# A change to a kernel

A Trainium2 kernel in Tile. Each change is traced through the code before it is run; then its result is given, and at the end why.

## The inputs

From the reference program:

~~~python
D_MODEL = 1024
BATCH = 1
SEQ = 512
DEPTH = 2
GRID_W = 64
CTX_LEN = 256
EPS = 1e-6
N_Q_HEADS = 8
N_KV_HEADS = 2
HEAD_DIM = 64
Q_PER_KV = N_Q_HEADS // N_KV_HEADS
ATTN_WIDTH = N_Q_HEADS * HEAD_DIM
KV_WIDTH = N_KV_HEADS * HEAD_DIM
Q_BLOCK = 128
ROPE_THETA = 10000.0
POOL_WINDOWS = (2, 4, 8, 16)
POOL_GROUP = 128
POOL_WIDTH = POOL_GROUP * len(POOL_WINDOWS)
SG_GROUPS = 4
SG_GROUP_WIDTH = 128
SG_CHUNK = 128
SG_WIDTH = SG_GROUPS * SG_GROUP_WIDTH
CONV_WIDTH = 512
CONV_K = 3
EVEN_IN = ATTN_WIDTH + 2 * KV_WIDTH + POOL_WIDTH
ODD_IN = 2 * SG_WIDTH + 3 * CONV_WIDTH
MIX_WIDTH = ATTN_WIDTH + POOL_WIDTH
N_GROUPS = 4
EXPERTS_PER_GROUP = 4
N_EXPERTS = N_GROUPS * EXPERTS_PER_GROUP
TOP_K = 2
D_EXPERT = 256
kernel_name = 'hybrid_diffusion_attn_pool_sgmlp_conv_hmoe'
~~~

The reference program's inputs, by name, type and shape:

~~~text
x: float32 [1, 512, 1024]
c: float32 [1, 1024]
ctx: float32 [1, 256, 1024]
c_ctx: float32 [1024]
mod_w: float32 [2, 1024, 6144]
mod_b: float32 [2, 6144]
norm1_g: float32 [2, 1024]
norm2_g: float32 [2, 1024]
even_w_in: float32 [1, 1024, 1280]
q_gain: float32 [1, 64]
k_gain: float32 [1, 64]
pool_w: float32 [1, 4, 128, 128]
pool_scale: float32 [1, 512]
even_w_out: float32 [1, 1024, 1024]
odd_w_in: float32 [1, 1024, 2560]
sg_gain: float32 [1, 4, 128]
sg_w: float32 [1, 4, 128, 128]
sg_b: float32 [1, 4, 128]
conv_w: float32 [1, 3, 1, 512]
odd_w_out: float32 [1, 1024, 1024]
router_g_w: float32 [2, 1024, 4]
router_g_b: float32 [2, 4]
router_e_w: float32 [2, 1024, 16]
router_e_b: float32 [2, 16]
w_gate: float32 [2, 16, 1024, 256]
w_up: float32 [2, 16, 1024, 256]
w_down: float32 [2, 16, 256, 1024]
~~~

## The kernel

This version passes the check below. Parts that the changes do not touch are left out, as marked.

~~~python
from contextlib import ExitStack
import numpy as np
import concourse.bass as bass
import concourse.bacc as bacc
import concourse.tile as tile
from concourse import mybir
from concourse.bass_utils import run_bass_kernel_spmd
F32 = mybir.dt.float32
F32R = mybir.dt.float32r
BF16 = mybir.dt.bfloat16
I32 = mybir.dt.int32
AF = mybir.ActivationFunctionType
ALU = mybir.AluOpType
AX = mybir.AxisListType
PSUM = bass.MemoryType.PSUM
ENG = mybir.EngineType
D = 1024
SEQ = 512
CTX = 256
NT = SEQ // 128
KT = D // 128
NH = 8
HD = 64
NKEY = CTX + SEQ
NKC = NKEY // 128
NE = 16
DE = 256
CAP = 128
# ... lines 29 to 35 stand in the diff
        out[name] = (o, n)
        o += n
    return out, o
C_COLS, C_N = _layout([("ident", 128), ("jsel", 4), ("jrow", 4), ("iota", 129), ("tri", 128), ("pcol", 1),
                       ("rc", 256), ("rs", 256), ("inv", 64), ("xid", NX), ("p2", 64)])
C_FIRST = 136
V_COLS, V_N = _layout([("c", 16), ("n1", 16), ("psc", 4), ("sgg", 4), ("cw", 12),
                       ("qg", 64), ("qgs", 64), ("kg", 64), ("kgs", 64), ("rb", 40),
                       ("bsh", 16), ("bsc", 16)])
def shape_constants():
    a = np.zeros((128, C_N), np.float32)
    def put(name, v):
        o, n = C_COLS[name]
# ... lines 49 to 55 stand in the diff
    pos = np.arange(SEQ)
    rows = (pos // 64).astype(np.float32)[:, None] * inv
    cols = (pos % 64).astype(np.float32)[:, None] * inv
    rc = np.concatenate([np.cos(rows), np.cos(rows), np.cos(cols), np.cos(cols)], 1).astype(np.float32)
    rs = np.concatenate([-np.sin(rows), np.sin(rows), -np.sin(cols), np.sin(cols)], 1).astype(np.float32)
    put("rc", rc.reshape(NT, 128, 64).transpose(1, 0, 2).reshape(128, 256))
# ... lines 62 to 64 left out
    for g, w in enumerate(WINS):
        lo = np.clip(t - w // 2, 0, SEQ)
# ... lines 67 to 72 left out
    js = np.zeros((128, 2, 2), np.float32)
# ... lines 74 to 84 left out
    def put(name, v):
        o, n = V_COLS[name]
        a[:, o:o + n] = v
# ... lines 88 to 102 left out
def lay_out(i):
# ... lines 104 to 124 left out
    out["woe"] = dense(f["even_w_out"][0], 0, D, 512, 4)
    out["wodd"] = dense(f["odd_w_in"][0], 0, 2560, 512, 4)
    out["woo"] = dense(f["odd_w_out"][0], 0, D, 512, 4)
    out["poolw"] = f["pool_w"][0].transpose(1, 0, 2).reshape(128, 512)
    out["sgw"] = f["sg_w"][0].transpose(2, 0, 1).reshape(128, 512)
    out["sgb"] = np.broadcast_to(f["sg_b"].reshape(1, 512), (128, 512))
# ... lines 131 to 138 stand in the diff
CUT, SQ, G2Q = (0, 640), (1,), 1
WE, WR, WS = (32, 20), (0, 0, 20), (12, 24)
RAW1, RAW2, RAW3 = 4, 6, 1
# ... lines 142 to 149 stand in the diff
FLY, FLY0 = 2, 15
AH, G2, G3 = 3, 2, 4
PL = SEQ + 16
class Builder:
    def __init__(self, tc, ins, out):
        self.tc, self.nc, self.i, self.out = tc, tc.nc, ins, out
# ... lines 156 to 161 left out
    def C(self, name, lo=0, hi=None):
        o, n = C_COLS[name]
        if o < C_FIRST:
            return self.cst0[:, o + lo:o + (n if hi is None else hi)]
        o -= C_FIRST
        return self.cst[:, o + lo:o + (n if hi is None else hi)]
    def V(self, name, lo=0, hi=None):
        o, n = V_COLS[name]
        return self.vec[:, o + lo:o + (n if hi is None else hi)]
    def pool(self, es, name, bufs=1, **kw):
        return es.enter_context(self.tc.tile_pool(name=name, bufs=bufs, reuse_waits="tile", **kw))
# ... lines 173 to 212 left out
    def raw(self, src, pool=None):
        t = (pool or self.rawp).tile([128, 2048], F32, name="raw")
        self.last_load = self.nc.sync.dma_start(t, src).ins
        return t
    def raw_any(self, src):
# ... lines 218 to 228 left out
        if len(self.flight) > FLY and self.nraw > FLY0:
            self.tc.add_manual_dep(self.last_load, self.flight[-1 - FLY].name,
                                   mybir.DependencyInfo(mybir.DependencyClass.Sync, mybir.DependencyReason.DATA),
                                   reason="few loads in flight")
        if GATE <= self.nraw <= RAW1 + RAW2 + RAW3 + 2:
            self.tc.add_manual_dep(self.last_load, self.gather[1].name,
# ... lines 235 to 237 left out
    def split(self, src):
        nc = self.nc
        hi = self.wsp.tile([128, 1024], F32R, name="wh")
        lo = self.wsp.tile([128, 1024], F32R, name="wl")
        self.last_hi = nc.scalar.copy(hi, src).ins
        nc.vector.tensor_tensor(lo, src, hi.bitcast(F32), op=ALU.subtract)
        return hi, lo
    def split_to(self, hi, lo, src):
        nc = self.nc
        nc.scalar.copy(hi, src)
        nc.vector.tensor_tensor(lo, src, hi.bitcast(F32), op=ALU.subtract)
# ... lines 249 to 264 left out
    def in_turn(self):
        prev = []
        def link(ins):
            if prev:
                self.tc.add_manual_dep(ins, prev[-1].name,
# ... lines 270 to 273 left out
    def in_turn_with(self, ins, before):
        self.tc.add_manual_dep(ins, before.name,
                               mybir.DependencyInfo(mybir.DependencyClass.NoSync, mybir.DependencyReason.DATA),
                               reason="in turn")
    def rsqrt(self, out, ss, n):
        for ins in self.rsqrt_steps(out, ss, n):
            pass
        return ins
    def setup(self):
# ... lines 283 to 291 left out
        self.ident = self.C("ident")
        self.ones_b = k.tile([128, 128], BF16, name="ones_b")
        nc.vector.memset(self.ones_b, 1.0)
        self.tri_b = k.tile([128, 128], BF16, name="tri_b")
        self.sc = k.tile([128, 16], F32, name="silu_c")
        nc.scalar.activation(self.sc, self.V("c"), AF.Silu)
        self.ada = self.adap.tile([128, 512], F32, name="ada")
        nc.vector.memset(self.ada, 0.0)
        self.rw = k.tile([128, 2, KT * 20], F32, name="rw")
        self.s1 = [k.tile([128, KT, 2], F32, name=f"s1_{l}") for l in range(2)]
# ... lines 302 to 310 stand in the diff
        self.bc = {}
    def table(self, func):
        t = self.sm.tile([128, 1], F32, name="tbl", bufs=1)
        self.nc.scalar.activation(t, self.ident[:, 0:1], func)
    def warm(self, n, after=None, sync=False, out=None):
        kind = mybir.DependencyClass.Sync if sync else mybir.DependencyClass.NoSync
        for _ in range(n):
            m = self.nc.tensor.matmul(self.ada if out is None else out, self.ones_b, self.ones_b[:, None, :].to_broadcast([128, 4, 128]),
                                      start=True, stop=True).ins
            if after is not None:
                self.tc.add_manual_dep(m, after.name, mybir.DependencyInfo(kind, mybir.DependencyReason.DATA),
                                       reason="clock")
                after = None
# ... lines 324 to 353 left out
    def ahead(self, loads, n=2):
# ... lines 355 to 396 left out
        ps = self.ada[:, 32:52]
        for kt in range(KT):
            nc.tensor.matmul(ps, col[:, kt // 4, kt % 4:kt % 4 + 1].to_broadcast([128, 128]), rw[:, kt // 4, kt % 4],
                             start=(kt == 0), stop=(kt == KT - 1))
        nc.vector.tensor_tensor(self.cb[l], ps, self.V("rb", 20 * l, 20 * l + 20), op=ALU.add)
# ... lines 402 to 405 left out
        def load(G, hf, kp):
            src = self.i["modw"][l, G, 2 * kp:2 * kp + 2, :, hf * 1024:(hf + 1) * 1024]
            return self.raw(src.rearrange("k p n -> p k n")).rearrange("p (k n) -> p k n", k=2)
# ... lines 409 to 411 left out
                nc.tensor.matmul(self.ada[r:r + 1], self.C("iota", 1, 2), acc[:, j * 512:(j + 1) * 512],
                                 start=True, stop=True, tile_position=(0, r))
# ... lines 414 to 425 left out
                acc = self.ad.tile([128, 1024], F32, name="acc", bufs=2)
# ... lines 427 to 437 left out
        for _ in range(LAG):
# ... lines 439 to 441 left out
    def back_end(self, l, G, n2=None):
# ... lines 443 to 450 left out
        nc.gpsimd.dma_start(self.rowd[l, G - 1], row.rearrange("(j r) n -> j r n", r=32)[:, 0])
        self.router_parts(l, row, 2 if G == 1 else 0)
    def bcasts(self, eng=None):
        for nm in ("g1", "s2", "sh2"):
# ... lines 455 to 461 stand in the diff
    def row_ss(self, s, pool, nm="junk", bufs=1):
        ss = self.sm.tile([128, 1], F32, name="ss", bufs=4)
        junk = pool.tile([128, D], BF16, name=nm, bufs=bufs)
        self.last_sq = self.nc.scalar.activation(junk, s, AF.Square, accum_out=ss).ins
        return ss
    def row_rstd(self, s, pool, nm="junk", bufs=1):
# ... lines 468 to 476 left out
        for _ in range(4):
# ... lines 478 to 487 left out
    def mod_T(self, xns, l, m, hi, lo, kt, ps, tmp, act=False, after=None):
# ... lines 489 to 502 left out
    def chunk(self, w, c, nk):
        per = nk // 2
        h, l = self.split(w[:, c * 1024:(c + 1) * 1024])
        h, l = (v.rearrange("p (k n) -> p k n", k=per) for v in (h, l))
        return [(c * per + k, h[:, k], l[:, k]) for k in range(per)]
# ... lines 508 to 510 left out
    def mm3(self, out, ah, al, bh, bl, start, stop):
        t = self.nc.tensor
        t.matmul(out, ah, bh, start=start, stop=False, skip_group_check=True)
        t.matmul(out, ah, bl, start=False, stop=False, skip_group_check=True)
        t.matmul(out, al, bh, start=False, stop=stop, skip_group_check=True)
    def dense_tok(self, raws, aT, pp, toks=range(NT)):
        outs = {t: pp.tile([128, 512], F32, name="acc", bufs=self.nacc) for t in toks}
# ... lines 518 to 527 left out
        outs = [pp.tile([128, 512], F32, name="acc", bufs=self.nacc) for _ in range(4)]
# ... lines 529 to 546 left out
    def even_mixer(self):
        nc, tc, i = self.nc, self.tc, self.i
        with ExitStack() as es:
# ... lines 550 to 555 left out
            with ExitStack() as e1:
# ... lines 557 to 562 left out
                qs = [pp.tile([128, 512], F32, name="acc", bufs=4) for _ in range(NT)]
                with ExitStack() as e2:
                    X = self.pool(e2, "ev_x")
                    cx = X.tile([128, 2, D], F32, name="cx")
                    wkv = X.tile([128, 2048], F32, name="wkv")
                    with ExitStack() as e3:
# ... lines 569 to 571 left out
                        wq = [self.raw(i["wq"][0, 0])]
                        m += [self.front_load(0, f) for f in range(1, 4)]
                        wq.append(self.raw(i["wq"][0, 1]))
                        nc.sync.dma_start(cx, i["ctx"].rearrange("(t p) d -> p t d", p=128))
                        self.late_loads()
                        xns = self.normed([self.h[:, t] for t in range(NT)], N)
                        with tc.issue_after(self.last_sq):
# ... lines 579 to 585 stand in the diff
                                self.mm3(out[t] if isinstance(out, list) else out[:, t], xh[:, kt, sl], xl[:, kt, sl], h, l,
                                         start(t), kt == KT - 1)
# ... lines 588 to 591 left out
                        def T(f):
                            for kt in (2 * f, 2 * f + 1):
                                self.mod_T(xns, 0, 0, xh, xl, kt, pp.tile([128, 512], F32, name="tr"), N,
                                           after=self.last_hi if kt == 0 else None)
# ... lines 596 to 622 left out
                    ps = [pp.tile([128, 512], F32, name="acc", bufs=4) for _ in range(4)]
# ... lines 624 to 671 left out
                            pt = self.rawp.tile([128, 2048], F32, name="raw")
# ... lines 673 to 759 left out
                sp = pp.tile([128, 1024], F32, name="sp", bufs=2)
# ... lines 761 to 766 left out
                st["last"] = nc.vector.tensor_reduce(mx, sp[:, :NKEY], axis=AX.X, op=ALU.max).ins
# ... lines 768 to 782 left out
                    tp = pp.tile([128, 512], F32, name="tp", bufs=2)[:, :384].rearrange("p (c n) -> p c n", c=3)
# ... lines 784 to 788 left out
            def values(h, tt):
                kv = h // 4
                ph, pl = st.pop(("p", h, tt))
                po = pp.tile([128, 512], F32, name="po")
                for c in range(NKC):
                    nc.tensor.matmul(po[:, :256], vst[:, c, kv], ph[:, c], start=(c == 0), stop=False)
                    nc.tensor.matmul(po[:, :256], vst[:, c, kv], pl[:, c], start=False, stop=(c == NKC - 1))
                os = S.tile([128, 256], F32, name="os")
                nc.scalar.copy(os, po[:, :256])
                ri = self.sm.tile([128, 2], F32, name="ri", bufs=4)
                nc.vector.reciprocal(ri, st.pop(("sm", h, tt)))
                ov = po[:, 256:256 + 2 * HD].rearrange("p (t d) -> p t d", t=2)
                for t2 in range(2):
                    nc.tensor.matmul(ov[:, t2], os[:, t2 * 128:(t2 + 1) * 128], self.C("p2"), start=True, stop=True)
                if h % 2 == 0:
                    st["otm"] = S.tile([128, 2, 2, HD], F32, name="otm")
                otm = st["otm"]
                nc.vector.tensor_tensor(otm[:, :, h % 2], ov, ri[:, :, None].to_broadcast([128, 2, HD]), op=ALU.mult)
                if h % 2:
                    p3 = pp.tile([128, 512], F32, name="po")[:, :256]
                    for t2 in range(2):
                        nc.tensor.transpose(p3[:, t2 * 128:(t2 + 1) * 128], otm[:, t2].rearrange("p a d -> p (a d)"), self.ident)
                    ts = slice(tt * 256, (tt + 1) * 256)
                    self.split_to(self.mixhead[:, 0, h // 2, ts], self.mixhead[:, 1, h // 2, ts], p3)
# ... lines 813 to 852 left out
        ps = pp.tile([128, 512], F32, name="po")
# ... lines 854 to 938 left out
        t = self.opp.tile([128, 1024], F32, name="sp", bufs=2)
        return [t[:, 0:512], t[:, 512:1024]]
    def op_load(self, wname, half):
        ws = {c: self.raw(self.i[wname][half, c]) for c in (1, 0)}
        return [lambda c=c, c2=c2: [(4 * c + k, h, lo) for k, h, lo in self.chunk(ws[c], c2, 4)] for c, c2 in self.ORDER]
    def op_proj(self, outs, ch, toks, kfirst, klast):
        for kt, h, lo in ch:
            m = (self.mixhead if kt < 4 else self.mixpool)[:, :, kt % 4]
            for t in toks:
                sl = slice(t * 128, (t + 1) * 128)
                self.mm3(outs[t], m[:, 0, sl], m[:, 1, sl], h, lo, kt == kfirst, kt == klast)
    def op_begin(self, wname):
        self.y0 = self.op_acc() + self.op_acc()
        self.opw = self.op_load(wname, 0)
        self.op_proj(self.y0, self.opw[0](), range(NT), 4, 3)
# ... lines 954 to 967 stand in the diff
            self.op_begin(wname)
        with ExitStack() as es:
            S = self.pool(es, f"op{l}")
# ... lines 971 to 975 left out
            def logits(src, half, dst):
                ps = pp.tile([128, 512], F32, name="tp", bufs=2).rearrange("p (k n) -> p k n", k=4)
# ... lines 978 to 981 left out
                def products():
                    for k4 in range(4):
                        kt = 4 * half + k4
                        m = nc.tensor.matmul(dst, tT[:, k4], rw[:, kt], start=False, stop=(kt == KT - 1),
                                             skip_group_check=True)
                    return m.ins
                return products
            def scaled(t, half):
                cs = slice(half * 512, (half + 1) * 512)
                if not half:
                    us[t] = S.tile([128, D], F32, name="u", bufs=3)
                return nc.vector.tensor_tensor(us[t][:, cs], self.h[:, t, cs], self.bc["s2"][:, cs], op=ALU.mult).ins
            def update(y, t, half):
                cs = slice(half * 512, (half + 1) * 512)
                z = S.tile([128, 512], F32, name="yo", bufs=2)
                nc.vector.tensor_tensor(z, y, self.bc["g1"][:, cs], op=ALU.mult)
                (nc.gpsimd if half == 0 else nc.vector).tensor_tensor(self.h[:, t, cs], self.h[:, t, cs], z, op=ALU.add)
                last = scaled(t, half) if half or t < 2 else None
                junk = S.tile([128, 512], BF16, name="junk")
                nc.scalar.activation(junk, self.h[:, t, cs], AF.Square, accum_out=ssq[:, half, t:t + 1])
                if half:
                    nc.scalar.dma_start(accv[t], self.h[:, t])
                return last
# ... lines 1005 to 1065 left out
            rb = {}
            for t in (2, 3):
                for ch in late:
                    proj(yb, ch, (t,), 2, 5)
                if t == 2:
                    last = update(yb[t], t, 1)
# ... lines 1072 to 1081 left out
            with tc.issue_after(last_rs):
                for t in (2, 3):
                    lgs(t, rb[t])
    def moe(self, l):
        nc = self.nc
        with ExitStack() as es:
# ... lines 1088 to 1101 stand in the diff
        nc = self.nc
        v = nc.vector
        T3 = lambda nm: R.tile([128, NT, 4], F32, name=nm)
        T2 = lambda nm: R.tile([128, NT], F32, name=nm)
        T4 = lambda nm, dt=F32: R.tile([128, NT, 4, 4], dt, name=nm)
# ... lines 1107 to 1113 stand in the diff
            n = 4 - d
            last = 5 * (n - 1) + 1
            v.tensor_tensor(bt[:, :, d:d + last:5], e[:, :, d:4], e[:, :, 0:n], op=ALU.is_gt)
            v.tensor_tensor(bt[:, :, 4 * d:4 * d + last:5], e[:, :, 0:n], e[:, :, d:4], op=ALU.is_ge)
        rk = R.tile([128, NT, 5, 4], F32, name="rk")
        v.tensor_reduce(rk.rearrange("p t g e -> p (t g) e"), bt.rearrange("p a (i j) -> p a i j", j=4), axis=AX.X, op=ALU.add)
# ... lines 1120 to 1125 left out
        A = f(Ab)
        pos = pp.tile([128, 512], F32, name="hp")[:, :(NT + 1) * NE].rearrange("p (t e) -> p t e", e=NE)
        for t in range(NT + 1):
            for s in range(t):
                m = nc.tensor.matmul(pos[:, t], self.ones_b, A[:, s], start=(s == 0), stop=(t == NT and s == NT - 1))
# ... lines 1131 to 1137 stand in the diff
        yield pa, rec, cnt
        g = self.lg[:, :, 0:4]
        ev = self.lg[:, :, 4:20].rearrange("p t (g e) -> p t g e", g=4)
        v.scalar_tensor_tensor(E1, re, 0.0, gb, op0=ALU.is_equal, op1=ALU.mult)
        v.scalar_tensor_tensor(E2, re, 1.0, gb, op0=ALU.is_equal, op1=ALU.mult)
        gmx, eg = T2("gmx"), T3("eg")
        v.tensor_reduce(gmx, g, axis=AX.X, op=ALU.max)
# ... lines 1145 to 1156 left out
        v.tensor_reduce(gs, eg, axis=AX.X, op=ALU.add)
        w1, w2, den, Wt, tmpw = T2("w1"), T2("w2"), T2("den"), T4("Wt"), T4("tmpw")
        v.scalar_tensor_tensor(den, ex, 1.0, gs, op0=ALU.add, op1=ALU.mult)
        v.reciprocal(w1, den)
        v.tensor_tensor(w2, w1, ex, op=ALU.mult)
        v.tensor_tensor(f(Wt), f(E1), bE(w1), op=ALU.mult)
# ... lines 1163 to 1173 stand in the diff
        cnt = tb["cnt"]
        nb = R.tile([128, NE], F32, name="nb")
        tmp = R.tile([128, NE], F32, name="nbt")
        v.tensor_scalar(nb, cnt, 128.0, None, op0=ALU.is_gt)
        for th in (256.0, 384.0):
            v.tensor_scalar(tmp, cnt, th, None, op0=ALU.is_gt)
            v.tensor_tensor(nb, nb, tmp, op=ALU.add)
        cs = R.tile([128, 2, 9 + NE], F32, name="cs")
# ... lines 1182 to 1194 left out
        v.tensor_tensor(off, xid, cb[:, None, 0:NE].to_broadcast([128, NX, NE]), op=ALU.subtract)
        v.tensor_scalar(off, off, -128.0, -128.0, op0=ALU.mult, op1=ALU.add)
        xe = R.tile([128, NX], F32, name="xe")
        v.tensor_tensor(selt, selx, self.C("iota", 0, NE)[:, None, :].to_broadcast([128, NX, NE]), op=ALU.mult)
        v.tensor_reduce(xe, selt, axis=AX.X, op=ALU.add)
# ... lines 1200 to 1217 stand in the diff
        with self.nc.allow_low_precision(reason="integers"):
# ... lines 1219 to 1228 stand in the diff
        rt = self.route(R, pp)
# ... lines 1230 to 1392 stand in the diff
        px = R.tile([128, NT, NE], F32, name="px")
        v.tensor_tensor(px, tb["pa"], tb["off"][:, x, None, :].to_broadcast([128, NT, NE]), op=ALU.add)
        v.tensor_tensor(px, px, tb["selx"][:, x, None, :].to_broadcast([128, NT, NE]), op=ALU.mult)
# ... lines 1396 to 1413 stand in the diff
            m, o = (256.0, l * NE * 256 + c * 128) if c < 2 else (128.0, l * NE * 128)
            v.scalar_tensor_tensor(wi[:, c:c + 1], tb["xe"][:, x:x + 1], m, pc, op0=ALU.mult, op1=ALU.add)
            v.tensor_scalar(wi[:, c:c + 1], wi[:, c:c + 1], float(o), None, op0=ALU.add)
        wii = R.tile([128, 3], I32, name="wii" + tag)
        v.tensor_copy(wii, wi)
        def load():
            ws = []
            for c in range(3):
                t = self.raw2.tile([128, 2048], F32, name="raw")
                src = self.i["wgu"] if c < 2 else self.i["wdn"]
                nc.gpsimd.indirect_dma_start(out=t, out_offset=None, in_=src,
                                             in_offset=bass.IndirectOffsetOnAxis(ap=wii[:, c:c + 1], axis=0),
# ... lines 1426 to 1432 stand in the diff
            tb["nx"][0:1, 0:1], engines=list(mybir.ALL_ENGINES), min_val=0, max_val=NX,
            skip_runtime_bounds_check_because="the number of further blocks")
# ... lines 1435 to 1447 stand in the diff
    arrays = lay_out(inputs)
    nc = bacc.Bacc("TRN2", target_bir_lowering=False, num_devices=1)
    ins = {n: nc.dram_tensor(n, arrays[n].shape, mybir.dt.from_np(arrays[n].dtype), kind="ExternalInput").ap()
           for n in NAMES}
    out = nc.dram_tensor("out", (SEQ, D), F32, kind="ExternalOutput").ap()
# ... lines 1453 to 1456 left out
~~~

## The check

Each version is built for the chip and then run in the instruction-level simulator with its race detector on. The run must end, and the outputs must be finite and agree with the reference within bounds. A version can fail by a data race, a semaphore race, a deadlock, NaN or inf, wrong values, a read of memory that it has not written, or a refusal by the build. The simulator fills memory that was never written with NaN and refuses most reads of bytes that still belong to an earlier tile. Tile gives a tile its slot at its first write; tiles of one tag take their slots in the order in which the code first writes them, while other ready work may be reordered; a deadlock over slots is found when the kernel is built.

## Change 1, to the kernel above

~~~diff
--- before.py
+++ after.py
@@ -29,7 +29,9 @@
 EPS = 1e-6
 WINS = (2, 4, 8, 16)
 NX = 7
-OOB = 4096.0
+HALF = D // 2
+ORD = [4 * (u % 4) + u // 4 for u in range(NE)]
+OOB = 8192.0
 def _layout(cols):
     out, o = {}, 0
     for name, n in cols:
@@ -49,7 +51,7 @@
         a[:, o:o + n] = v
     put("ident", np.eye(128))
     put("iota", np.arange(129)[None, :])
-    put("tri", np.triu(np.ones((128, 128)), 1))
+    put("tri", np.triu(np.ones((128, 128))))
     put("pcol", np.arange(128)[:, None])
     half = HD // 2
     inv = (np.float32(10000.0) ** (-np.arange(0, half, 2, dtype=np.float32) / np.float32(half))).astype(np.float32)
@@ -131,8 +133,8 @@
     rw = np.concatenate([f["router_g_w"], f["router_e_w"]], 2)
     out["rw"] = rw.reshape(2, KT, 128, 20).transpose(0, 2, 1, 3).reshape(2, 128, KT * 20)
     gu = np.stack([f["w_gate"], f["w_up"]], 3)
-    gu = gu.reshape(2, NE, 2, 4, 128, 2, DE).transpose(0, 1, 2, 4, 3, 5, 6)
-    out["wgu"] = gu.reshape(2 * NE * 2 * 128, 4 * 2 * DE)
+    gu = gu.reshape(2, NE, 2, 4, 128, 2, 2, DE // 2).transpose(0, 1, 2, 4, 3, 6, 5, 7)
+    out["wgu"] = np.ascontiguousarray(gu).reshape(2 * NE * 2 * 128, 4 * 2 * DE)
     wd = f["w_down"].reshape(2, NE, 2, 128, D).transpose(0, 1, 3, 2, 4)
     out["wdn"] = wd.reshape(2 * NE * 128, 2 * D)
     return {k: np.ascontiguousarray(v) for k, v in out.items()}
@@ -142,8 +144,7 @@
 STRAIGHT = (2, 0)
 CTX_ACT = True
 GATE = 13
-NAT = ((4, 0), (4, 0))
-YS, GB = 2, 3
+YS, GB = 3, 4
 AHD, LAG = 1, 1
 TK = (13, 14, 15, 17, 18, 19, 21, 22, 23, 25, 26, 27, 29, 30, 31, 33, 34, 36)
 FN, FD = 4, 7
@@ -302,9 +303,11 @@
         self.sh1 = [k.tile([128, KT, 2], F32, name=f"sh1_{l}") for l in range(2)]
         self.recI = k.tile([128, NT, 2], BF16, name="recI")
         for t in range(NT):
-            nc.gpsimd.memset(self.recI[:, t, 0:1], 128.0 * t - OOB)
-        self.oob = k.tile([128, 2], BF16, name="oob")
-        nc.gpsimd.memset(self.oob, OOB / 256)
+            nc.gpsimd.memset(self.recI[:, t, 0:1], 256.0 * t - OOB)
+        self.oob = k.tile([128, 5], BF16, name="oob")
+        nc.gpsimd.memset(self.oob, 0.0)
+        nc.gpsimd.memset(self.oob[0:1, 0:1], OOB)
+        nc.gpsimd.memset(self.oob[64:65, 0:1], 1.0)
         self.gather = {}
         self.cb = [k.tile([128, 20], F32, name=f"cb{l}") for l in range(2)]
         self.rowd = self.dr.tile([2, 2, 4, 512], F32, name="rowd")
@@ -455,7 +458,7 @@
             self.bcast(nm, self.bcp, eng)
     def bcast(self, nm, pool, eng=None):
         t = pool.tile([128, D], F32, name="bc_" + nm)
-        G, j = {"g1": (0, 0), "sh2": (0, 2), "s2": (1, 0), "g2": (1, 2)}[nm]
+        G, j = {"g1": (0, 0), "sh2": (0, 2), "s2": (1, 0)}[nm]
         src = self.rowd[self.l, G:G + 1, j:j + 2].rearrange("a j n -> a (j n)")
         (eng or self.nc.gpsimd).dma_start(t, src.to_broadcast([128, D]))
         self.bc[nm] = t
@@ -579,7 +582,7 @@
                             nc.scalar.dma_start(self.cst, i["cst"][:, C_FIRST:])
                             self.table(AF.Exp)
                         nc.gpsimd.tensor_copy(self.tri_b, self.C("tri"))
-                        nc.gpsimd.tensor_copy(self.recI[:, :, 1], self.C("pcol").to_broadcast([128, NT]))
+                        nc.gpsimd.tensor_scalar(self.recI[:, :, 1], self.C("pcol").to_broadcast([128, NT]), 2.0, None, op0=ALU.mult)
                         def mm(out, kt, h, l, start):
                             for t in range(NT):
                                 sl = slice(t * 128, (t + 1) * 128)
@@ -954,14 +957,16 @@
     def out_proj(self, wname, l):
         nc, tc = self.nc, self.tc
         R = self.R
-        self.td = self.dr.tile([SEQ, D], F32, name=f"td{l}")
-        self.acc = self.out if l == 1 else self.dr.tile([SEQ, D], F32, name="hd")
-        tdv = self.td.rearrange("(t p) d -> t p d", p=128)
-        accv = self.acc.rearrange("(t p) d -> t p d", p=128)
+        self.td = self.dr.tile([2 * SEQ, HALF], F32, name=f"td{l}")
+        self.acc = self.out.rearrange("s (h d) -> (s h) d", h=2) if l == 1 else self.dr.tile([2 * SEQ, HALF], F32, name="hd")
+        tdv = self.td.rearrange("(t p h) d -> t p (h d)", p=128, h=2)
+        accv = self.acc.rearrange("(t p h) d -> t p (h d)", p=128, h=2)
         self.lg = R.tile([128, NT, 20], F32, name="lg")
         self.bt = R.tile([128, NT * 5, 16], F32, name="bt")
         nc.gpsimd.memset(self.bt, 0.0)
-        self.bcast("g2", R, nc.scalar if G2Q else nc.gpsimd)
+        g2 = self.bc["g2"] = R.tile([128, HALF], F32, name="bc_g2")
+        for j in range(2):
+            (nc.scalar if G2Q else nc.gpsimd).dma_start(g2[64 * j:64 * j + 64], self.rowd[l, 1, 2 + j:3 + j].to_broadcast([64, HALF]))
         rw = self.rw[:, l].rearrange("p (k n) -> p k n", k=KT)
         if l:
             self.opp = self.pool(self.mx, "op_ps", space=PSUM)
@@ -1088,14 +1093,19 @@
             R = self.R = self.pool(es, f"mt{l}")
             self.raw3 = self.pool(es, f"raw3_{l}", bufs=RAW3) if RAW3 else None
             self.nraw = 0
-            self.gbuf = [R.tile([128, D], F32, name=f"gath{j}") for j in range(GB)]
+            self.gbuf = [R.tile([128, 2, HALF], F32, name=f"gath{j}") for j in range(GB)]
             for g in self.gbuf:
-                nc.scalar.activation(g, self.h[:, 0], AF.Copy, scale=0.0)
+                nc.scalar.activation(g.rearrange("p b d -> p (b d)"), self.h[:, 0], AF.Copy, scale=0.0)
+            self.ys = [R.tile([128, 2, HALF], F32, name=f"ys{j}") for j in range(YS)]
+            for y in self.ys:
+                nc.gpsimd.memset(y, 0.0)
+            self.added = {}
             self.experts(l, es)
             if l == 0:
-                accv = self.acc.rearrange("(t p) d -> t p d", p=128)
+                accv = self.acc.rearrange("(t p h) d -> t p (h d)", p=128, h=2)
                 for t in range(NT):
                     ld = nc.sync.dma_start(self.h[:, t], accv[t]).ins
+                    self.behind_adds(ld)
                     if not t:
                         self.h_load = ld
     def route(self, R, pp):
@@ -1107,7 +1117,8 @@
         f = lambda z: z.rearrange("p t g e -> p t (g e)")
         bE = lambda ap: ap[:, :, None].to_broadcast([128, NT, NE])
         tE = lambda z: z.rearrange("p t e -> p e t")
-        rec = R.tile([128, NE, NT, 3], BF16, name="rec")
+        rec = R.tile([128, NE, NT, 5], BF16, name="rec")
+        nc.gpsimd.tensor_copy(rec[:, :, :, 0:2], self.recI[:, None].to_broadcast([128, NE, NT, 2]))
         bt = self.bt
         e = self.lg.rearrange("p t (g e) -> p (t g) e", e=4)
         for d in range(1, 4):
@@ -1131,7 +1142,7 @@
             if t < NT:
                 nc.tensor.matmul(pos[:, t], self.tri_b, A[:, t], start=(t == 0), stop=True)
         pa = R.tile([128, NT, NE], F32, name="pa")
-        v.scalar_tensor_tensor(pa, pos[:, 0:NT], 1.0, A, op0=ALU.add, op1=ALU.mult)
+        v.tensor_tensor(pa, pos[:, 0:NT], A, op=ALU.mult)
         cnt = R.tile([128, NE], F32, name="cnt")
         v.tensor_copy(cnt, pos[:, NT])
         self.warm(WR[1], m.ins)
@@ -1163,11 +1174,11 @@
         v.tensor_tensor(f(tmpw), f(E2), bE(w2), op=ALU.mult)
         v.tensor_tensor(Wt, Wt, tmpw, op=ALU.add)
         wr, wq = R.tile([128, NE, NT], F32, name="wr"), R.tile([128, NE, NT], F32, name="wq")
-        v.tensor_copy(rec[:, :, :, 0], tE(f(Wt)))
-        v.tensor_tensor(wr, tE(f(Wt)), rec[:, :, :, 0], op=ALU.subtract)
-        v.tensor_copy(rec[:, :, :, 1], wr)
-        v.tensor_tensor(wq, wr, rec[:, :, :, 1], op=ALU.subtract)
-        v.tensor_copy(rec[:, :, :, 2], wq)
+        v.tensor_copy(rec[:, :, :, 2], tE(f(Wt)))
+        v.tensor_tensor(wr, tE(f(Wt)), rec[:, :, :, 2], op=ALU.subtract)
+        v.tensor_copy(rec[:, :, :, 3], wr)
+        v.tensor_tensor(wq, wr, rec[:, :, :, 3], op=ALU.subtract)
+        v.tensor_copy(rec[:, :, :, 4], wq)
         yield
     def route_extra(self, R, tb):
         nc, v = self.nc, self.nc.vector
@@ -1200,18 +1211,18 @@
         nx = R.tile([1, 1], I32, name="nx")
         v.tensor_copy(nx, cs[0:1, 0, 8 + NE:9 + NE])
         tb.update(selx=selx, off=off, xe=xe, nx=nx)
-    def onehot(self, pos, pool, eng):
-        oh = pool.tile([128, NT, 128], BF16, name="oh")
-        eng.tensor_tensor(oh, self.C("iota", 1, 129)[:, None, :].to_broadcast([128, NT, 128]),
-                          pos[:, :, None].to_broadcast([128, NT, 128]), op=ALU.is_equal)
-        return oh
-    def slots(self, oh, rec, ps):
+    def onehot(self, pos, b, pool):
+        oh = pool.tile([128, NT, 2, 64], BF16, name="oh", bufs=3)
+        io = self.C("iota", 1 + 64 * b, 65 + 64 * b)
+        self.nc.vector.tensor_tensor(oh, io[:, None, None, :].to_broadcast([128, NT, 2, 64]),
+                                     pos[:, :, None, None].to_broadcast([128, NT, 2, 64]), op=ALU.is_equal)
+        return oh.rearrange("p t h s -> p t (h s)")
+    def slots(self, oh, rec, ps, ids=True):
+        n = ps.shape[-1]
+        if ids:
+            self.nc.tensor.matmul(ps, self.tri_b, self.oob[:, :n], start=True, stop=False)
         for t in range(NT):
-            self.nc.tensor.matmul(ps, oh[:, t], rec[:, t], start=(t == 0), stop=(t == NT - 1))
-    def slot_ids(self, oh, ps):
-        self.nc.tensor.matmul(ps, self.ones_b, self.oob, start=True, stop=False)
-        for t in range(NT):
-            m = self.nc.tensor.matmul(ps, oh[:, t], self.recI[:, t], start=False, stop=(t == NT - 1))
+            m = self.nc.tensor.matmul(ps, oh[:, t], rec[:, t], start=(t == 0 and not ids), stop=(t == NT - 1))
         return m.ins
     def decode_idx(self, ps, n, R, tag):
         idx = R.tile([128, n], I32, name="idx" + tag)
@@ -1219,10 +1230,10 @@
             return idx, self.nc.vector.tensor_reduce(idx, ps[:, :, 0:2], axis=AX.X, op=ALU.add).ins
     def decode_w(self, ps, n, R, tag):
         w = R.tile([128, n], F32, name="w" + tag)
-        self.nc.vector.tensor_reduce(w, ps[:, :, 2:5], axis=AX.X, op=ALU.add)
+        self.nc.vector.tensor_reduce(w, ps, axis=AX.X, op=ALU.add)
         return w
     def experts(self, l, es):
-        nc = self.nc
+        nc, tc = self.nc, self.tc
         R = self.R
         S = self.pool(es, f"mo{l}", bufs=2)
         pp = self.pool(es, f"mop{l}", space=PSUM)
@@ -1230,163 +1241,197 @@
         pa, rec, cnt = next(rt)
         tb = dict(pa=pa, rec=rec, cnt=cnt)
         gui, dni = self.i["wgu"], self.i["wdn"]
-        ids, ws_, th, ws = {}, {}, {}, {}
+        ids, ws_, th, ws, gu, nrows = {}, {}, {}, {}, {}, {}
         def table(n):
-            return pp.tile([128, 512], F32, name="hp")[:, :n * 5].rearrange("p (e c) -> p e c", c=5)
+            return pp.tile([128, 512], F32, name="hp")[:, :n * 10].rearrange("p (e c) -> p e c", c=5)
         def group(a, b):
             sp = table(b - a)
-            for e in range(a, b):
-                oh = self.onehot(pa[:, :, e], S, nc.vector)
-                self.slot_ids(oh, sp[:, e - a, 0:2])
-                self.slots(oh, rec[:, e], sp[:, e - a, 2:5])
-            idx, _ = self.decode_idx(sp, b - a, R, str(a))
-            w = self.decode_w(sp, b - a, R, str(a))
-            for e in range(a, b):
-                ids[e], ws_[e] = idx[:, e - a:e - a + 1], w[:, e - a:e - a + 1]
+            for u in range(a, b):
+                for k in range(2):
+                    self.slots(self.onehot(pa[:, :, ORD[u]], k, S), rec[:, ORD[u]], sp[:, 2 * (u - a) + k])
+            n = 2 * (b - a)
+            idx, _ = self.decode_idx(sp, n, R, str(a))
+            w = self.decode_w(sp[:, :, 2:5], n, R, str(a))
+            for u in range(a, b):
+                for k in range(2):
+                    j = 2 * (u - a) + k
+                    ids[u, k], ws_[u, k] = idx[:, j:j + 1], w[:, j:j + 1]
         def first_group():
             sp = table(2)
-            ohs = []
-            for e in range(2):
-                ohs.append(self.onehot(pa[:, :, e], S, nc.vector))
-                m = self.slot_ids(ohs[e], sp[:, e, 0:2])
-                ids[e], last = self.decode_idx(sp[:, e:e + 1], 1, R, f"f{e}")
-                self.rows(e, ids[e])
-                if e:
-                    self.warm(WR[2], m)
-                    th.update({n: self.unit_a(n, S, pp) for n in range(2)})
-            with self.tc.issue_after(last):
+            ohs = {}
+            for k in range(2):
+                for u in range(2):
+                    j = 2 * u + k
+                    ohs[u, k] = oh = self.onehot(pa[:, :, ORD[u]], k, R)
+                    m = self.slots(oh, rec[:, ORD[u], :, 0:2], sp[:, j, 0:2])
+                    ids[u, k], last = self.decode_idx(sp[:, j:j + 1], 1, R, f"f{j}")
+                    self.rows(u, k, ids[u, k])
+                    if k == 0 and u:
+                        self.warm(WR[2], m)
+                        th.update({(n, 0): self.unit_t(n, 0, S, pp) for n in range(2)})
+            with tc.issue_after(last):
                 next(rt)
-            for e in range(2):
-                self.slots(ohs[e], rec[:, e], sp[:, e, 2:5])
-                ws_[e] = self.decode_w(sp[:, e:e + 1], 1, R, f"f{e}")
+            for u in range(2):
+                for k in range(2):
+                    j = 2 * u + k
+                    self.slots(ohs[u, k], rec[:, ORD[u], :, 2:5], sp[:, j, 2:5], False)
+            w = self.decode_w(sp[:, :, 2:5], 4, R, "f")
+            for u in range(2):
+                for k in range(2):
+                    ws_[u, k] = w[:, 2 * u + k:2 * u + k + 1]
             return last
-        def load(e):
-            if e >= NE:
-                return xload[e - NE]()
-            le = l * NE + e
+        def load(u):
+            if u >= NE:
+                return xload[u - NE]()
+            le = l * NE + ORD[u]
             ws = [self.raw_any(gui[(le * 2 + c) * 128:(le * 2 + c + 1) * 128]) for c in range(2)]
             ws.append(self.raw_any(dni[le * 128:(le + 1) * 128]))
             return ws
+        def counts():
+            c = R.tile([1, NE], I32, name="cnti")
+            nc.vector.tensor_copy(c.rearrange("p (a b) -> p a b", a=4), cnt[0:1].rearrange("p (b a) -> p a b", a=4))
+            regs = []
+            for u in range(0, NE, 4):
+                _, r = nc.values_load_multi_w_load_instructions(
+                    c[0:1, u:u + 4], engines=[ENG.PE, ENG.Activation, ENG.DVE], min_val=0, max_val=SEQ,
+                    skip_runtime_bounds_check_because="numbers of tokens")
+                regs += r
+            return regs
         nst = STRAIGHT[l]
         n = NE + nst
         xload = {}
         last = first_group()
         ahead = 2
         ws[0] = load(0)
-        with self.tc.issue_after(last):
-            gu = {0: self.gu_first(th[0], ws[0], S, pp)}
+        with tc.issue_after(last):
+            gu[0] = self.gu_new(pp)
+            self.gu_half(gu[0], th[0, 0], ws[0], 0)
+            self.gu_half(gu[0], th.pop((0, 0)), ws[0], 1)
         for u in range(n):
             if u + 1 < n:
                 ws[u + 1] = load(u + 1)
             if u == 0:
-                with self.tc.issue_after(last):
-                    self.gu_second(gu[u], th[u], ws[u])
+                with tc.issue_after(last):
+                    regs = counts()
                 group(2, 6)
-            else:
-                self.gu_second(gu[u], th[u], ws[u])
             if u == G2:
                 group(6, 10)
             if u == G3:
                 group(10, 16)
             if u == 5:
-                with self.tc.issue_after(last):
+                with tc.issue_after(last):
                     self.route_extra(R, tb)
             if u == 6:
                 for x in range(nst):
-                    (ids[NE + x], ws_[NE + x]), xload[x] = self.extra_tables(l, x, tb, S, pp, str(x))
+                    (ids[NE + x, 0], ids[NE + x, 1]), (ws_[NE + x, 0], ws_[NE + x, 1]), xload[x] = self.extra_tables(l, x, tb, S, pp, str(x))
             while ahead < min(n, u + AH + 1):
-                self.rows(ahead, ids[ahead])
+                for k in range(2):
+                    self.rows(ahead, k, ids[ahead, k])
                 ahead += 1
             if u + 2 < n:
-                th[u + 2] = self.unit_a(u + 2, S, pp)
+                th[u + 2, 0] = self.unit_t(u + 2, 0, S, pp)
             if u + 1 < n:
-                gu[u + 1] = self.gu_first(th[u + 1], ws[u + 1], S, pp)
-            self.down(gu.pop(u), ids[u], ws_[u], ws.pop(u), S, pp, self.gather[ahead - 1])
+                gu[u + 1] = self.gu_new(pp)
+                self.gu_half(gu[u + 1], th[u + 1, 0], ws[u + 1], 0)
+            hf = self.hidden(gu.pop(u), S, pp)
+            def rest():
+                if u + 1 < n:
+                    self.gu_half(gu[u + 1], th[u + 1, 0], ws[u + 1], 1)
+            def one():
+                self.down(hf, u, 0, ws_[u, 0], ws[u], pp)
+            def both():
+                t1 = self.unit_t(u, 1, S, pp)
+                one()
+                g1 = self.gu_new(pp)
+                self.gu_half(g1, t1, ws[u], 0)
+                self.gu_half(g1, t1, ws[u], 1)
+                rest()
+                h1 = self.hidden(g1, S, pp)
+                self.down(h1, u, 1, ws_[u, 1], ws[u], pp)
+            if u < NE:
+                with tc.If(regs[u] > 64) as cmp:
+                    both()
+                with cmp.Else():
+                    one()
+                    rest()
+            else:
+                both()
+            th.pop((u + 1, 0), None)
+            ws.pop(u)
+            for k in range(2):
+                self.add_rows(u, k, ids[u, k], self.gather[ahead - 1])
         if l == 0:
             self.pre = [self.raws("wodd", g) for g in (1, 2)]
         self.extras(l, tb, S, pp, nst)
-    def rows(self, n, idx):
-        self.gather[n] = self.nc.gpsimd.indirect_dma_start(out=self.gbuf[n % len(self.gbuf)], out_offset=None,
+    def rows(self, u, k, idx):
+        self.gather[u] = self.nc.gpsimd.indirect_dma_start(out=self.gbuf[u % len(self.gbuf)][:, k], out_offset=None,
                                                            in_=self.td,
                                                            in_offset=bass.IndirectOffsetOnAxis(ap=idx, axis=0),
-                                                           bounds_check=SEQ - 1, oob_is_err=False).ins
-    def unit_a(self, n, S, pp):
-        nc = self.nc
-        g = self.gbuf[n % len(self.gbuf)]
-        ks = KT - NAT[self.l][0]
-        th = S.tile([128, ks, 128], F32R, name="th")
-        tl = S.tile([128, ks, 128], F32R, name="tl")
-        tf = S.tile([128, NAT[self.l][0], 128], F32, name="tf")
-        for a in range(2):
-            tp = pp.tile([128, 4, 128], F32, name="tp", bufs=2)
-            for k4 in range(4):
-                kt = 4 * a + k4
-                nc.tensor.transpose(tp[:, k4], g[:, kt * 128:(kt + 1) * 128], self.ident)
-            n = min(max(ks - 4 * a, 0), 4)
-            if n:
-                self.split_to(th[:, 4 * a:4 * a + n], tl[:, 4 * a:4 * a + n], tp[:, :n])
-            if n < 4:
-                nc.scalar.copy(tf[:, 4 * a + n - ks:4 * a + 4 - ks], tp[:, n:])
-        return th, tl, tf
-    def gu_first(self, tht, ws, S, pp):
-        gu = pp.tile([128, 2, DE], F32, name="gu", bufs=2)
-        self.gu_half(gu, tht, ws, 0)
-        return gu
-    def gu_second(self, gu, tht, ws):
-        self.gu_half(gu, tht, ws, 1)
-    def gu_half(self, gu, tht, ws, c):
-        th, tl, tf = tht
-        ks = KT - NAT[self.l][0]
-        guf = gu.rearrange("p a b -> p (a b)")
-        for c2 in range(2):
-            kt = 4 * c + 2 * c2
-            if kt < ks:
-                for k4, h, lo in self.chunk(ws[c], c2, 4):
-                    kt = 4 * c + k4
-                    self.mm3(guf, th[:, kt], tl[:, kt], h, lo, kt == 0, kt == KT - 1)
-            else:
-                for a in range(2):
-                    self.nc.tensor.matmul(guf, tf[:, kt + a - ks], ws[c][:, (2 * c2 + a) * 512:(2 * c2 + a + 1) * 512],
-                                          start=False, stop=(kt + a == KT - 1), skip_group_check=True)
-    def down(self, gu, idx, w, ws, S, pp, after=None):
-        nc = self.nc
-        sg = S.tile([128, DE], F32, name="sg")
-        nc.scalar.activation(sg, gu[:, 0], AF.Silu)
-        hm = S.tile([128, DE], F32, name="hm")
-        nc.vector.tensor_tensor(hm, gu[:, 1], sg, op=ALU.mult)
-        hp = pp.tile([128, 512], F32, name="hp")[:, :256].rearrange("p (a b) -> p a b", a=2)
+                                                           bounds_check=2 * SEQ - 1, oob_is_err=False).ins
+    def unit_t(self, u, k, S, pp):
+        nc = self.nc
+        g = self.gbuf[u % len(self.gbuf)]
+        tp = pp.tile([128, 4, 128], F32, name="tp", bufs=2)
+        for c in range(4):
+            nc.tensor.transpose(tp[:, c], g[:, k, c * 128:(c + 1) * 128], self.ident)
+        tf = S.tile([128, 4, 128], F32, name="tf", bufs=3)
+        nc.scalar.copy(tf[:, 0:2], tp[:, 0:2])
+        nc.vector.tensor_copy(tf[:, 2:4], tp[:, 2:4])
+        return tf
+    def gu_new(self, pp):
+        return pp.tile([128, DE], F32, name="gu", bufs=2)
+    def gu_half(self, gu, tf, ws, c):
+        for k4 in range(4):
+            for j in range(2):
+                self.nc.tensor.matmul(gu[64 * j:64 * j + 64], tf[:, k4, 64 * c:64 * c + 64],
+                                      ws[c][:, k4 * 512 + j * 256:k4 * 512 + j * 256 + 256],
+                                      start=(c == k4 == 0), stop=(c == 1 and k4 == 3), tile_position=(0, 64 * j),
+                                      skip_group_check=True)
+    def hidden(self, gu, S, pp):
+        nc = self.nc
+        sg = S.tile([128, 128], F32, name="sg")
+        nc.scalar.activation(sg, gu[:, 0:128], AF.Silu)
+        hm = S.tile([128, 128], F32, name="hm")
+        nc.vector.tensor_tensor(hm, gu[:, 128:256], sg, op=ALU.mult)
+        hp = pp.tile([128, 512], F32, name="hp")[:, :128]
+        nc.tensor.transpose(hp, hm, self.ident)
+        hf = S.tile([128, 128], F32, name="hf")
+        nc.scalar.copy(hf, hp)
+        return hf
+    def down(self, hf, u, k, w, ws, pp):
+        nc = self.nc
+        yp = pp.tile([128, HALF], F32, name="yp", bufs=2)
         for j in range(2):
-            nc.tensor.transpose(hp[:, j], hm[:, j * 128:(j + 1) * 128], self.ident)
-        js = 2 - NAT[self.l][1]
-        if js:
-            hh = S.tile([128, js, 128], F32R, name="hh")
-            hl = S.tile([128, js, 128], F32R, name="hl")
-            self.split_to(hh, hl, hp[:, :js])
-        if NAT[self.l][1]:
-            hf = S.tile([128, NAT[self.l][1], 128], F32, name="hf")
-            nc.scalar.copy(hf, hp[:, js:])
-        ys = S.tile([128, D], F32, name="ys", bufs=YS)
-        yp = [pp.tile([128, 512], F32, name="yp", bufs=2) for _ in range(2)]
-        for j in range(2):
-            if j < js:
-                h, lo = self.split(ws[2][:, j * 1024:(j + 1) * 1024])
             for c in range(2):
-                cs = slice(c * 512, (c + 1) * 512)
-                if j < js:
-                    self.mm3(yp[c], hh[:, j], hl[:, j], h[:, cs], lo[:, cs], j == 0, j == 1)
+                nc.tensor.matmul(yp[64 * c:64 * c + 64], hf[:, 64 * j:64 * j + 64],
+                                 ws[2][:, j * 1024 + c * 512:j * 1024 + c * 512 + 512],
+                                 start=(j == 0), stop=(j == 1), tile_position=(0, 64 * c), skip_group_check=True)
+        nc.vector.scalar_tensor_tensor(self.ys[u % len(self.ys)][:, k], yp, w, self.bc["g2"], op0=ALU.mult, op1=ALU.mult)
+    def add_rows(self, u, k, idx, after=None):
+        tc = self.tc
+        s = self.nc.gpsimd.indirect_dma_start(out=self.acc, out_offset=bass.IndirectOffsetOnAxis(ap=idx, axis=0),
+                                              in_=self.ys[u % len(self.ys)][:, k], in_offset=None,
+                                              bounds_check=2 * SEQ - 1, oob_is_err=False, compute_op=ALU.add).ins
+        if after is not None:
+            tc.add_manual_dep(s, after.name, mybir.DependencyInfo(mybir.DependencyClass.NoSync, mybir.DependencyReason.DATA),
+                              reason="gathers first")
+        if u < NE:
+            g = u % 4
+            for (v, kk), o in self.added.items():
+                if v == u or v % 4 != g:
+                    tc.declare_no_dep(s, o.name, reason="other rows")
                 else:
-                    nc.tensor.matmul(yp[c], hf[:, j - js], ws[2][:, j * 1024 + c * 512:j * 1024 + c * 512 + 512],
-                                     start=(j == 0), stop=(j == 1), skip_group_check=True)
-        for c in range(2):
-            cs = slice(c * 512, (c + 1) * 512)
-            nc.vector.scalar_tensor_tensor(ys[:, cs], yp[c], w, self.bc["g2"][:, cs], op0=ALU.mult, op1=ALU.mult)
-        s = nc.gpsimd.indirect_dma_start(out=self.acc, out_offset=bass.IndirectOffsetOnAxis(ap=idx, axis=0),
-                                         in_=ys, in_offset=None, bounds_check=SEQ - 1, oob_is_err=False,
-                                         compute_op=ALU.add).ins
-        if after is not None:
-            self.tc.add_manual_dep(s, after.name,
-                                   mybir.DependencyInfo(mybir.DependencyClass.NoSync, mybir.DependencyReason.DATA),
-                                   reason="gathers first")
+                    self.wait_for(s, o)
+        else:
+            self.behind_adds(s)
+        self.added[u, k] = s
+    def wait_for(self, ins, before):
+        self.tc.add_manual_dep(ins, before.name,
+                               mybir.DependencyInfo(mybir.DependencyClass.Sync, mybir.DependencyReason.DATA),
+                               reason="the same rows")
+    def behind_adds(self, ins):
+        for o in self.added.values():
+            self.wait_for(ins, o)
     def extra_tables(self, l, x, tb, S, pp, tag):
         nc, v = self.nc, self.nc.vector
         R = self.R
@@ -1396,18 +1441,18 @@
         pos = R.tile([128, NT], F32, name="posx")
         v.tensor_reduce(pos, px, axis=AX.X, op=ALU.add)
         rx = R.tile([128, NT, 3, NE], F32, name="rx")
-        v.tensor_tensor(rx, tb["rec"].rearrange("p e t c -> p t c e"),
+        v.tensor_tensor(rx, tb["rec"][:, :, :, 2:5].rearrange("p e t c -> p t c e"),
                         tb["selx"][:, x, None, None, :].to_broadcast([128, NT, 3, NE]), op=ALU.mult)
         rr = R.tile([128, NT, 3], F32, name="rr")
         v.tensor_reduce(rr, rx, axis=AX.X, op=ALU.add)
-        rb = R.tile([128, NT, 3], BF16, name="rrb")
-        v.tensor_copy(rb, rr)
-        sp = pp.tile([128, 512], F32, name="hp")[:, :5].rearrange("p (e c) -> p e c", c=5)
-        oh = self.onehot(pos, S, v)
-        self.slot_ids(oh, sp[:, 0, 0:2])
-        self.slots(oh, rb, sp[:, 0, 2:5])
-        idx, _ = self.decode_idx(sp, 1, R, "x" + tag)
-        w = self.decode_w(sp, 1, R, "x" + tag)
+        rb = R.tile([128, NT, 5], BF16, name="rrb")
+        v.tensor_copy(rb[:, :, 2:5], rr)
+        v.tensor_copy(rb[:, :, 0:2], self.recI)
+        sp = pp.tile([128, 512], F32, name="hp")[:, :10].rearrange("p (e c) -> p e c", c=5)
+        for k in range(2):
+            self.slots(self.onehot(pos, k, S), rb, sp[:, k])
+        idx, _ = self.decode_idx(sp, 2, R, "x" + tag)
+        w = self.decode_w(sp[:, :, 2:5], 2, R, "x" + tag)
         wi = R.tile([128, 3], F32, name="wif")
         pc = self.C("pcol")
         for c in range(3):
@@ -1426,7 +1471,7 @@
                                              bounds_check=src.shape[0] - 1, oob_is_err=False)
                 ws.append(t)
             return ws
-        return (idx, w), load
+        return [idx[:, k:k + 1] for k in range(2)], [w[:, k:k + 1] for k in range(2)], load
     def extras(self, l, tb, S, pp, x0):
         nc, tc = self.nc, self.tc
         _, regs = nc.values_load_multi_w_load_instructions(
@@ -1435,13 +1480,16 @@
         with ExitStack() as es:
             for x in range(x0, NX):
                 es.enter_context(tc.If(regs[0] > x))
-                (idx, w), load = self.extra_tables(l, x, tb, S, pp, "d")
+                ids, w, load = self.extra_tables(l, x, tb, S, pp, "d")
                 ws = load()
-                self.rows(x, idx)
-                th = self.unit_a(x, S, pp)
-                gu = self.gu_first(th, ws, S, pp)
-                self.gu_second(gu, th, ws)
-                self.down(gu, idx, w, ws, S, pp)
+                for k in range(2):
+                    self.rows(x, k, ids[k])
+                    gu = self.gu_new(pp)
+                    tf = self.unit_t(x, k, S, pp)
+                    for c in range(2):
+                        self.gu_half(gu, tf, ws, c)
+                    self.down(self.hidden(gu, S, pp), x, k, w[k], ws, pp)
+                    self.add_rows(NE + x, k, ids[k])
 NAMES = ["x", "ctx", "cst", "vec", "modw", "modb", "n2", "wq", "wkv", "wp", "woe", "wodd", "woo",
          "poolw", "sgw", "sgb", "rw", "wgu", "wdn"]
 def kernel(**inputs):
~~~

### Trace

1. Hunks in order.
 - OOB 8192, `HALF` 512, `ORD` added.
 - `tri` becomes inclusive.
 - `wgu` becomes [p, k4, j, gate/up, 128].
 - `NAT` goes; `YS, GB = 3, 4`.
 - `recI` and `oob` get new contents.
 - `g2` leaves `bcast` and becomes a [128, 512] tile filled by two DMAs.
 - `td`/`acc` become 1024 half-rows.
 - `gbuf` and `ys` become [128, 2, 512] tiles in R, and `self.added` appears.
 - `rec` grows to 5 columns; `pa` loses its +1.
 - `onehot` now covers 64 slots twice, tag `oh`, `bufs=3`; `slots` absorbs `slot_ids`.
 - `first_group`, `counts`, the unit loop with `tc.If`, `unit_t`, `gu_half`, `hidden`, `down`, `add_rows`, `extra_tables` and `extras` are rewritten.

2. Ids. Is the decoded row right? `tri_b[k, m]` is 1 for k <= m. `oob` holds 8192 in row 0 and 1 in row 64, so the first matmul gives 8192 for m < 64 and 8193 above. The one-hot adds 256t - 8192 + 2p. The sum is 2(128t + p) + h, a half-row from 0 to 1023. Values such as 7936 = 31·256 and 254 = 127·2 are exact in bf16. An empty slot decodes to 8192 or more and fails `bounds_check=2 * SEQ - 1`, so it is skipped.

3. Positions. Inclusive `tri` makes `pos` count the token itself, so `pos * A` equals the old (exclusive + 1) * A. `iota` columns 1+64b to 64+64b match positions 1..64 and 65..128. The same slots appear in both 64-wide halves, which is what h needs.

4. Weights. The `wgu` transpose (l, e, c, p, k4, j, gate/up, n) puts columns k4·512 + j·256 to +256 at gate 128 then up 128 for hidden half j. `gu_half` reads exactly those. The outputs `gu[64*j:64*j+64]` lie in different quadrants, so each `start` clears only its own; the PSUM page of the Trainium skill gives the zero region as bank × written quadrants. After the transpose in `hidden`, column 64j+s is half j of token s, and `down` uses `ws[2][:, j*1024...]` for that j. This agrees.

5. PSUM count: hp 1, tp 2, gu 2, yp 2 and `ada` 1 make 8 banks, as before.

6. First group, slot by slot. `first_group` calls `self.onehot(pa[:, :, ORD[u]], k, R)`, and `onehot` takes `pool.tile([128, NT, 2, 64], BF16, name="oh", bufs=3)`. R has no other printed `oh`. Trips are (k, u) = (0,0), (0,1), (1,0), (1,1):
 - trip 1: `ohs[0,0]` takes slot 0;
 - trip 2: `ohs[1,0]` takes slot 1;
 - trip 3: `ohs[0,1]` takes slot 2;
 - trip 4: `ohs[1,1]` needs a fourth slot, so it must wait for the release of `ohs[0,0]`.

7. Question: is `ohs[0,0]` finished with by then? It is not. After the loop, `self.slots(ohs[u, k], rec[:, ORD[u], :, 2:5], sp[:, j, 2:5], False)` reads all four. Release of `ohs[0,0]` therefore depends on those four matmuls, j = 0. They read `rec` columns 2 to 4.

8. Question: could reordering run those matmuls early, ahead of trip 4? Columns 2 to 4 are written by `v.tensor_copy(rec[:, :, :, 2], ...)` and the lines that follow it, between the first yield of `route` and the next one. That stretch runs inside `with tc.issue_after(last): next(rt)`. `last` has been overwritten each trip, so it is the reduce of j = 3, on DVE. Every DVE instruction of that stretch gets an edge to it. The reduce needs the id matmuls of `ohs[1,1]`, and these need its one-hot.

9. The ring: one-hot (1,1) → release of `ohs[0,0]` → weight matmul j = 0 → `rec[:, :, :, 2:5]` → DVE stretch behind `last` → reduce j = 3 → id matmul of `ohs[1,1]` → one-hot (1,1). No member depends on data values, and none can be moved ahead of another. The old code had two one-hots in S with two slots, so the ring did not exist. It sits in layer 0, on the build's own scheduling path.

10. `group` uses tag `oh` in S. Each one-hot there is read once by `slots` straight away, so three slots suffice.

11. Unit loop. tf: at a middle trip u the live tiles are tf(u+1), tf(u+2) and t1, which is three slots with `bufs=3`. gu: `hidden` has read `gu[u]` before the If, so `g1` may take its slot beside `gu[u+1]`. gbuf: `rows(u+3)` overwrites slot (u-1)%4, whose last reads stand in the previous trip. These close. Every printed instruction in the If is on PE, ACT or DVE, matching the engines that load `regs`; `cnti` is permuted to `ORD` order.

12. Unordered adds. `declare_no_dep` covers the two blocks of one unit, which hold different tokens, and units with different u % 4. `ORD[u] // 4` is u % 4, the expert group. The name `gb` and the E1/E2 lines point to both experts lying in one best group, so rows differ; the lines that form `gb` are left out. Same-group adds get `wait_for`.

13. Late blocks in `extras`: `down(..., x, k, ...)` writes `ys[x % 3]`, yet `add_rows(NE + x, ...)` reads `ys[(16 + x) % 3]`, the next buffer. The row index is right and the data is stale, so values go wrong whenever a late block runs. That depends on the routing: layer 1 needs an expert above 128 tokens, and layer 0 more than two further blocks.

14. Space. gath grows 12 to 16 KiB, ys 8 to 12, `oh` 2 to 6; th/tl/tf shrink 12 to 6, hh/hl to hf 4 to 1, `bc_g2` 4 to 2, sg and hm 4 to 2. The visible growth is small, and the total cannot be formed from the printed lines.

15. Ranking. The slot ring of steps 6 to 9 is certain on every schedule and stops the build before any value exists. The `ys` mismatch of step 13 is conditional and would show only in a run. The forecast is a deadlock over the `oh` slots, found while building.

Verdict before the run: it deadlocks (chance of passing: 4 in 100).

### Result

The version deadlocked.

~~~text
DeadlockException: Deadlock detected!
Tile raw_3855 (needed by I-3856, InstDMACopy from kernel.py::216) is waiting for a slot of tag 'raw' (without tag= or offset=, a tile's tag is its name) of pool 'raw2_0' (bufs=6); all of that tag's slots are held by raw_3325, raw_3327, raw_3329, raw_3348, raw_3350, raw_3352.
Tile hp_3400 (needed by I-3403, InstMatmult from kernel.py::1223) is waiting for a slot of tag 'hp' (without tag= or offset=, a tile's tag is its name) of pool 'mop0' (bufs=1); all of that tag's slots are held by hp_3184.
Tile oh_3257 (needed by I-3258, InstTensorTensor from kernel.py::1217) is waiting for a slot of tag 'oh' (without tag= or offset=, a tile's tag is its name) of pool 'mt0' (bufs=3); all of that tag's slots are held by oh_3185, oh_3197, oh_3245.
Tile oh_3422 (needed by I-3423, InstTensorTensor from kernel.py::1217) is waiting for a slot of tag 'oh' (without tag= or offset=, a tile's tag is its name) of pool 'mo0' (bufs=3); all of that tag's slots are held by oh_3401, oh_3408, oh_3415.
If the tiles on a line above must be live at the same time, raise bufs= for their tag or give some of them another tag.
  line 1501, in kernel: with tile.TileContext(nc) as tc:
~~~

## Trying a fix

Steps 6 to 9 found it: oh_3257 is the fourth one-hot of `mt0`, blocked by oh_3185, oh_3197 and oh_3245. The mo0 `oh`, `hp` and `raw` lines likely queue behind it. Four slots are needed in `first_group`. Step 13's separate `ys` mismatch is mended too.

~~~diff
--- before.py
+++ after.py
@@ -1212,6 +1212,6 @@
         v.tensor_copy(nx, cs[0:1, 0, 8 + NE:9 + NE])
         tb.update(selx=selx, off=off, xe=xe, nx=nx)
-    def onehot(self, pos, b, pool):
-        oh = pool.tile([128, NT, 2, 64], BF16, name="oh", bufs=3)
+    def onehot(self, pos, b, pool, bufs=2):
+        oh = pool.tile([128, NT, 2, 64], BF16, name="oh", bufs=bufs)
         io = self.C("iota", 1 + 64 * b, 65 + 64 * b)
         self.nc.vector.tensor_tensor(oh, io[:, None, None, :].to_broadcast([128, NT, 2, 64]),
@@ -1263,5 +1263,5 @@
                 for u in range(2):
                     j = 2 * u + k
-                    ohs[u, k] = oh = self.onehot(pa[:, :, ORD[u]], k, R)
+                    ohs[u, k] = oh = self.onehot(pa[:, :, ORD[u]], k, R, 4)
                     m = self.slots(oh, rec[:, ORD[u], :, 0:2], sp[:, j, 0:2])
                     ids[u, k], last = self.decode_idx(sp[:, j:j + 1], 1, R, f"f{j}")
@@ -1489,5 +1489,5 @@
                     for c in range(2):
                         self.gu_half(gu, tf, ws, c)
-                    self.down(self.hidden(gu, S, pp), x, k, w[k], ws, pp)
+                    self.down(self.hidden(gu, S, pp), NE + x, k, w[k], ws, pp)
                     self.add_rows(NE + x, k, ids[k])
 NAMES = ["x", "ctx", "cst", "vec", "modw", "modb", "n2", "wq", "wkv", "wp", "woe", "wodd", "woo",
~~~

Four slots let all four one-hots live until their weight matmuls, so the ring opens. In `S` each one-hot is read at once, so two slots suffice; four plus two equals the previous three plus three, 6 KiB, and space does not grow. `down` and `add_rows` now name one `ys` buffer. Hidden risks remain: the unordered adds against the race detector, manual dependencies into `tc.If` blocks, and total space. A pass is somewhat likelier than not. Chance of passing: 66 in 100.

The patched version passed the check.

The run confirms that four slots in R open the ring and that two in `S` suffice; the patched version was not run on a chip. The patch cures the fault. It gives up the third slot in `S`, so at most two one-hots of `group` can be live at once. The mend of `down` in `extras` was not tested alone: the run does not show that a late block executed, so it is not proven.

## Why change 1 failed

The rule is Tile's: a slot is free only when all accessors of its tile are done, so a tile cannot take the slot of an earlier one whose last read is ordered behind the new tile's first write. The earlier code was protected because its count agreed, two one-hots and two slots. Splitting each unit into two blocks doubled the one-hots, while `bufs` rose only to 3.

On a chip. The build stops while the instructions are being ordered, so no program exists and nothing reaches a chip.

The trace in hindsight. Steps 6 to 9 decided it and hold. One phrase of step 14 is false: "The visible growth is small". Its own figures add 12 KiB and take away 13, a small net decrease. The passing run settles that the patched version fits, and forms no total.

Step 10 stands, since the patched version passed with two slots in `S`. Step 12 rested on left-out lines for `gb`; the run raised no race over the adds.

Step 13 holds on the printed lines, and no run showed it.

To carry over. When a change makes more tiles of one tag before their last reads, count the live tiles against `bufs`. Where they exceed it, check whether the last read that would free a slot is ordered, through `issue_after`, data or another dependency, behind the first write of the tile that waits for that slot.
